# Dense FFN down projection rewritten as one level of Strassen-Winograd: seven block products, with operand combinations on VectorE and a staged recombination into the residual

A Trainium2 kernel in raw Bass, reviewed for correctness before it was run.

## The reference

~~~python
import jax, jax.numpy as jnp
from jax import lax
import numpy as np
D_MODEL = 1024
BATCH = 1
SEQ = 256
DEPTH = 2
N_EVEN = (DEPTH + 1) // 2
N_ODD = DEPTH // 2
HEAD_DIM = 64
N_HEADS = D_MODEL // HEAD_DIM
N_KV_HEADS = 4
GROUP = N_HEADS // N_KV_HEADS
Q_WIDTH = N_HEADS * HEAD_DIM
KV_WIDTH = N_KV_HEADS * HEAD_DIM
QKV_WIDTH = Q_WIDTH + 2 * KV_WIDTH
WINDOW = 128
BLOCK = 128
NEG_INF = -1e30
POOL_WINDOWS = (2, 4, 8, 16)
N_POOL_GROUPS = len(POOL_WINDOWS)
POOL_GROUP_DIM = D_MODEL // N_POOL_GROUPS
D_FF = 2816
N_EXPERTS = 8
TOP_K = 2
D_FF_EXPERT = 3584
RMS_EPS = 1e-5
kernel_name = "hybrid_swa_sink_alibi_pool_moe_trunk"
def rms_norm(x, gain):
    xf = x.astype(jnp.float32)
    y = xf * lax.rsqrt(jnp.mean(xf * xf, axis=-1, keepdims=True) + RMS_EPS)
    return (y * gain.astype(jnp.float32)).astype(x.dtype)
def alibi_slopes(n_heads):
    return jnp.exp2(-8.0 * jnp.arange(1, n_heads + 1, dtype=jnp.float32) / n_heads)
def swiglu(h, w_gate, w_up, w_down):
    return (jax.nn.silu(h @ w_gate) * (h @ w_up)) @ w_down
def sliding_window_attention(h, w_qkv, sinks, w_o):
    B, S, _ = h.shape
    nb = S // BLOCK
    qkv = h @ w_qkv
    q, k, v = jnp.split(qkv, [Q_WIDTH, Q_WIDTH + KV_WIDTH], axis=-1)
    q = q.reshape(B, nb, BLOCK, N_KV_HEADS, GROUP, HEAD_DIM)
    k = k.reshape(B, nb, BLOCK, N_KV_HEADS, HEAD_DIM)
    v = v.reshape(B, nb, BLOCK, N_KV_HEADS, HEAD_DIM)
    def with_prev(t):
        prev = jnp.pad(t[:, :-1], ((0, 0), (1, 0), (0, 0), (0, 0), (0, 0)))
        return jnp.concatenate([prev, t], axis=2)
    kb, vb = with_prev(k), with_prev(v)
    s = jnp.einsum('bnqhgd,bnkhd->bhgnqk', q, kb,
                   preferred_element_type=jnp.float32) * (HEAD_DIM ** -0.5)
    blk = jnp.arange(nb)[:, None, None] * BLOCK
    q_pos = blk + jnp.arange(BLOCK)[None, :, None]
    k_pos = blk - BLOCK + jnp.arange(2 * BLOCK)[None, None, :]
    dist = q_pos - k_pos
    valid = (dist >= 0) & (dist < WINDOW) & (k_pos >= 0)
    slopes = alibi_slopes(N_HEADS).reshape(N_KV_HEADS, GROUP)
    bias = -slopes[:, :, None, None, None] * dist.astype(jnp.float32)[None, None]
    s = jnp.where(valid[None, None, None], s + bias[None], NEG_INF)
    sink = jnp.broadcast_to(sinks.astype(jnp.float32).reshape(1, N_KV_HEADS, GROUP, 1, 1, 1),
                            s.shape[:-1] + (1,))
    p = jax.nn.softmax(jnp.concatenate([s, sink], axis=-1), axis=-1)[..., :-1]
    o = jnp.einsum('bhgnqk,bnkhd->bnqhgd', p.astype(vb.dtype), vb)
    return o.reshape(B, S, Q_WIDTH) @ w_o
def pooling_mixer(h, w_pool, scale):
    B, S, D = h.shape
    groups = jnp.split(h, N_POOL_GROUPS, axis=-1)
    count = jnp.arange(1, S + 1, dtype=jnp.float32)[None, :, None]
    outs = []
    for g, w in zip(groups, POOL_WINDOWS):
        gf = g.astype(jnp.float32)
        c = lax.cumsum(gf, axis=1)
        lower = jnp.pad(c[:, :S - w], ((0, 0), (w, 0), (0, 0)))
        mean = (c - lower) / jnp.minimum(count, float(w))
        outs.append((mean - gf).astype(h.dtype))
    p = jnp.stack(outs, axis=2)
    y = jnp.einsum('bsgc,gcd->bsgd', p, w_pool).reshape(B, S, D)
    return y * scale
def moe_swiglu(h, w_router, w_gate, w_up, w_down):
    B, S, D = h.shape
    t = h.reshape(B * S, D)
    logits = jnp.dot(t, w_router, preferred_element_type=jnp.float32)
    top_val, top_idx = lax.top_k(logits, TOP_K)
    gates = jax.nn.softmax(top_val, axis=-1)
    combine = jnp.sum(jax.nn.one_hot(top_idx, N_EXPERTS, dtype=jnp.float32)
                      * gates[..., None], axis=1).astype(t.dtype)
    out = jnp.zeros_like(t)
    for e in range(N_EXPERTS):
        out = out + combine[:, e:e + 1] * swiglu(t, w_gate[e], w_up[e], w_down[e])
    return out.reshape(B, S, D)
def setup_inputs(seed: int = 0) -> dict:
    key = jax.random.key(seed)
    ks = jax.random.split(key, 24)
    f32 = jnp.float32
    nrm = lambda k, shape, scale: jax.random.normal(k, shape, f32) * scale
    gain = lambda k, shape: 1.0 + 0.05 * jax.random.normal(k, shape, f32)
    return {
        "x": jax.random.normal(ks[0], (BATCH, SEQ, D_MODEL), f32),
        "attn_norm": gain(ks[1], (N_EVEN, D_MODEL)),
        "attn_w_qkv": nrm(ks[2], (N_EVEN, D_MODEL, QKV_WIDTH), D_MODEL ** -0.5),
        "attn_sinks": nrm(ks[3], (N_EVEN, N_HEADS), 0.5),
        "attn_w_o": nrm(ks[4], (N_EVEN, Q_WIDTH, D_MODEL), Q_WIDTH ** -0.5),
        "ffn_norm": gain(ks[5], (N_EVEN, D_MODEL)),
        "ffn_w_gate": nrm(ks[6], (N_EVEN, D_MODEL, D_FF), D_MODEL ** -0.5),
        "ffn_w_up": nrm(ks[7], (N_EVEN, D_MODEL, D_FF), D_MODEL ** -0.5),
        "ffn_w_down": nrm(ks[8], (N_EVEN, D_FF, D_MODEL), D_FF ** -0.5),
        "pool_norm": gain(ks[9], (N_ODD, D_MODEL)),
        "pool_w": nrm(ks[10], (N_ODD, N_POOL_GROUPS, POOL_GROUP_DIM, POOL_GROUP_DIM), POOL_GROUP_DIM ** -0.5),
        "pool_scale": gain(ks[11], (N_ODD, D_MODEL)),
        "moe_norm": gain(ks[12], (N_ODD, D_MODEL)),
        "moe_w_router": nrm(ks[13], (N_ODD, D_MODEL, N_EXPERTS), D_MODEL ** -0.5),
        "moe_w_gate": nrm(ks[14], (N_ODD, N_EXPERTS, D_MODEL, D_FF_EXPERT), D_MODEL ** -0.5),
        "moe_w_up": nrm(ks[15], (N_ODD, N_EXPERTS, D_MODEL, D_FF_EXPERT), D_MODEL ** -0.5),
        "moe_w_down": nrm(ks[16], (N_ODD, N_EXPERTS, D_FF_EXPERT, D_MODEL), D_FF_EXPERT ** -0.5),
        "final_norm": gain(ks[17], (D_MODEL,)),
    }
def reference(x, attn_norm, attn_w_qkv, attn_sinks, attn_w_o,
              ffn_norm, ffn_w_gate, ffn_w_up, ffn_w_down,
              pool_norm, pool_w, pool_scale,
              moe_norm, moe_w_router, moe_w_gate, moe_w_up, moe_w_down,
              final_norm):
    for i in range(DEPTH):
        j = i // 2
        if i % 2 == 0:
            x = x + sliding_window_attention(rms_norm(x, attn_norm[j]), attn_w_qkv[j],
                                             attn_sinks[j], attn_w_o[j])
            x = x + swiglu(rms_norm(x, ffn_norm[j]), ffn_w_gate[j], ffn_w_up[j], ffn_w_down[j])
        else:
            x = x + pooling_mixer(rms_norm(x, pool_norm[j]), pool_w[j], pool_scale[j])
            x = x + moe_swiglu(rms_norm(x, moe_norm[j]), moe_w_router[j],
                               moe_w_gate[j], moe_w_up[j], moe_w_down[j])
    return rms_norm(x, final_norm)
_drawn_inputs = setup_inputs
def setup_inputs(seed=0):
    import zlib
    import numpy as np
    out = dict(_drawn_inputs(seed))
    spreads = {}
    factors = {}
    for name, (base, spread) in spreads.items():
        noise = np.random.default_rng([zlib.crc32(name.encode()), seed]).standard_normal(out[name].shape)
        drawn = base * np.exp(spread * noise) if base else spread * noise
        out[name] = __import__('jax').numpy.asarray(drawn.astype(out[name].dtype))
    for name, factor in factors.items():
        out[name] = (out[name] * factor).astype(out[name].dtype)
    return out
~~~

## The kernel before

This version passed the check below.

Parts that the change does not touch are left out, as marked.

~~~python
from contextlib import ExitStack
import concourse.bass as bass
from concourse import mybir
F32 = mybir.dt.float32
I32 = mybir.dt.int32
U32 = mybir.dt.uint32
ALU = mybir.AluOpType
ACT = mybir.ActivationFunctionType
AX_X = mybir.AxisListType.X
P = 128
BANK = 512
D, S, T = 1024, 256, 2
KD = D // P
HD, NH, NKV = 64, 16, 4
QW, KVW = NH * HD, NKV * HD
F0 = 2816
NE, FE = 8, 3584
EPS = 1e-5
WINDOWS = (2, 4, 8, 16)
FAR = 2.56e32
SLOTS = 6
LEAD_SLOTS = 4
SLOT = 7168
FFN_TILES = (6, 6, 5, 5)
NFT = sum(FFN_TILES)
FH = FE // 2
FJ = FH // 4
NI = FH // P
ID = NI // 2
BASE, EXT = 64, 32
CAP = BASE + EXT
ROUNDS = -(-S // CAP)
NIT = ROUNDS * NE
C_QKV, C_WO, C_FFN = 0, 3, 5
C_POOL = C_FFN + 12
C_MOE = C_POOL + 1
PER_IT = 12
MOE_SLOT = (4, 5, 2, 3, 0, 1)
assert NFT * P == F0 and PER_IT % SLOTS == 0 and ID * D == SLOT and KD * 2 * FJ == SLOT
UNITS = ((0, 0), (0, 1), (1, 0), (1, 1))
HTR_BANK = (0, 1, 4, 5)
def batches_of(u):
    sizes = [2 * (n + 1) for _, n in UNITS]
    first = sum(sizes[:u])
    pairs = [(b, kt) for b in range(2) for kt in ((1,) if UNITS[u][1] == 0 else (0, 1))]
    return [(first + i, b, kt) for i, (b, kt) in enumerate(pairs)]
class Steps:
    def __init__(self, eng, sem):
        self.eng, self.sem, self.n, self.loop = eng, sem, 0, 0
    def step(self, ins):
        ins.then_inc(self.sem, 1)
        self.n += 1
    def wait(self):
        self.eng.wait_ge(self.sem, self.n + self.loop)
    def link(self, ins):
        self.step(ins)
        self.wait()
def trunk_kernel(nc, x, norm_gains, attn_w_qkv, attn_sinks, attn_w_o, ffn_w_gate, ffn_w_up,
                 ffn_w_down, pool_w, pool_scale, moe_w_router, moe_w_gate,
                 moe_w_up, moe_w_down, final_norm, out):
    with ExitStack() as ctx:
        def sb(name, shape, dt=F32):
            return ctx.enter_context(nc.sbuf_tensor(name, shape, dt))
        def sem(name):
            return ctx.enter_context(nc.semaphore(name))
        bank = [ctx.enter_context(nc.psum_tensor(f"bank{i}", [P, BANK], F32)) for i in range(8)]
# ... lines 67 to 80 left out
        rstd = sb("rstd", [P, T])
        def part(t, at, *shape):
            n = 1
            for d in shape:
                n *= d
            v = t[:, at:at + n]
            if len(shape) == 2:
                v = v.rearrange("p (a b) -> p a b", a=shape[0])
            elif len(shape) == 3:
                v = v.rearrange("p (a b c) -> p a b c", a=shape[0], b=shape[1])
            elif len(shape) == 4:
                v = v.rearrange("p (a b c d) -> p a b c d", a=shape[0], b=shape[1], c=shape[2])
            return v
        prob = [part(ring[4], 2048 * u, 2, 4, 2 * P) for u in range(2)]
        pT = part(ring[4], 4096, 2, 2, 4, P)
        kT = part(ring[4], 6144, 2, S)
        vv = part(ring[4], 6656, T, KVW)
        hT = part(ring[5], 0, KD, S)
        qT = part(ring[5], 2048, 8, S)
        oT = part(ring[5], 4096, 8, S)
        dist = part(ring[5], 6144, 2 * P)
        iota_w = part(ring[5], 6400, 2 * P)
        iota_i = part(ring[5], 6656, 2 * P).bitcast(I32)
        aT = part(arena, 0, NFT, S)
        silu0 = part(arena, 5632, 2, S)
        band = part(arena, 6144, 4, S + P)
        poolT = part(arena, 0, KD, S)
        rT = part(arena, 2048, KD, S)
        scale_b = part(ring[1], 4096, D)
        upper = part(arena, 4096, P)
        ones = part(arena, 4096 + P, P)
        xg = part(arena, 0, KD, 2 * CAP)
        hid = part(arena, KD * 2 * CAP, FH)
        hg = part(arena, KD * 2 * CAP, NI, P)
        hidx = part(arena, KD * 2 * CAP + FH, FH)
        hgx = part(arena, KD * 2 * CAP + FH, NI, BASE)
        at = KD * 2 * CAP + 2 * FH
        sil = part(arena, at, 2, FJ)
        silx = part(arena, at + 2 * FJ, FJ)
        y = part(arena, at + 3 * FJ, 2, BANK)
        sc = part(arena, at + 3 * FJ + 2 * BANK, 4, P)
        assert at + 3 * FJ + 3 * BANK == 8000
        final_b = part(ring[4], 0, D)
        disp = sb("disp", [P, T, 2 * CAP])
        dispw = sb("dispw", [P, T, 2 * P])
# ... lines 126 to 141 left out
        OVER, COL = NIT + 2, NIT + 3
# ... lines 143 to 164 left out
        nrm_ready = sem("nrm_ready")
        x_ready = sem("x_ready")
        tr_done = sem("tr_done")
        hT_ready = sem("hT_ready")
        qkv_done = sem("qkv_done")
        q_ready = sem("q_ready")
        kv_ready = sem("kv_ready")
        s_done = sem("s_done")
        s_read = sem("s_read")
        negm_ready = sem("negm_ready")
        exp_done = sem("exp_done")
        prob_ready = sem("prob_ready")
        pt_done = sem("pt_done")
        pt_ready = sem("pt_ready")
        pv_done = sem("pv_done")
        o_ready = sem("o_ready")
        proj_done = sem("proj_done")
        gu_done = sem("gu_done")
        silu_ready = sem("silu_ready")
        a_ready = sem("a_ready")
        down0_done = sem("down0_done")
        pooled = sem("pooled")
        poolT_ready = sem("poolT_ready")
        router_ready = sem("router_ready")
        mixh_done = sem("mixh_done")
        xh_ready = sem("xh_ready")
        rT_ready = sem("rT_ready")
        mix_done = sem("mix_done")
        logits_done = sem("logits_done")
        mask_ready = sem("mask_ready")
        gap_ready = sem("gap_ready")
        rank_done = sem("rank_done")
        flags_ready = sem("flags_ready")
        disp_ready = sem("disp_ready")
        dispw_ready = sem("dispw_ready")
        gather_done = sem("gather_done")
# ... lines 201 to 230 left out
        def out_rows(t):
            return ring[5][:, t * D:t * D + D]
        def cols(i, a, w):
            return ring[i][:, 0:a * w].rearrange("p (a w) -> p a w", a=a)
        def piece(w, at, a, n):
            return w[at:at + P * a * n].rearrange("(p a n) -> p a n", p=P, a=a)
        stream = []
        for c in (2, 0, 1):
            stream.append((cols(len(stream) % LEAD_SLOTS, KD, BANK), attn_w_qkv[c]))
        for m in range(2):
            stream.append((cols(len(stream) % LEAD_SLOTS, 4, D), attn_w_o[m]))
        f = 0
        for n in FFN_TILES:
            for w in (ffn_w_gate, ffn_w_up):
                stream.append((cols(len(stream) % LEAD_SLOTS, KD, n * P), piece(w, f * P * D, KD, n * P)))
            f += n
        f = 0
        for n in FFN_TILES:
            stream.append((cols(len(stream) % LEAD_SLOTS, n, D), piece(ffn_w_down, f * P * D, n, D)))
            f += n
        stream.append((cols(len(stream) % LEAD_SLOTS, KD, 2 * P), pool_w))
        assert len(stream) == C_MOE
        landed = [0] * SLOTS
        ready_at = []
        for n in range(C_MOE):
            landed[n % LEAD_SLOTS] += 32 if n == C_POOL else 16
            ready_at.append((n % LEAD_SLOTS, landed[n % LEAD_SLOTS]))
        tiles = [sum(FFN_TILES[:j + 1]) for j in range(4)]
        read_by = [(qkv_done, 2), (qkv_done, 4), (qkv_done, 6), (proj_done, 1), (proj_done, 3)]
        read_by += [(gu_done, tiles[j]) for j in range(4) for _ in range(2)]
        read_by += [(down0_done, 1), (down0_done, 2), (down0_done, 3), (down0_done, 5), (mix_done, 2)]
        assert len(read_by) == C_MOE
        def moe_slot(c):
            return MOE_SLOT[c % SLOTS]
        def moe_full(it, c):
            return landed[moe_slot(c)] + 32 * it + 16 * (c // SLOTS + 1)
        block = ctx.enter_context(nc.Block())
        @block.sync
        def _(sp):
            xt = x[0].rearrange("(t p) d -> t p d", p=P)
            sp.dma_start(xres[:, 0, :], xt[0]).then_inc(x_in[0], 16)
            sp.dma_start(gains[:, :], norm_gains).then_inc(gains_in, 16)
            sp.dma_start(xres[:, 1, :], xt[1]).then_inc(x_in[1], 16)
            kv, kv_src = stream[C_QKV]
            sp.dma_start(kv[:, 0:KD // 2, :], kv_src[:, 0:KD // 2, :]).then_inc(kv_half, 16)
            sp.dma_start(kv[:, KD // 2:KD, :], kv_src[:, KD // 2:KD, :]).then_inc(full[0], 16)
            sp.wait_ge(full[0], 16)
            def load_chunk(it, e, c):
                s = moe_slot(c)
                if c < 8:
                    w = (moe_w_up if c % 2 else moe_w_gate)[bass.ds(e, 1), c // 2]
                else:
                    w = moe_w_down[bass.ds(e, 1), c - 8]
                sp.dma_start(ring[s][:, :], w.rearrange("o p n -> (o p) n")).then_inc(full[s], 16)
            for n, (dst, src) in list(enumerate(stream))[1:]:
                if n == 2:
                    sp.dma_start(sinks_b[:, :], attn_sinks[0:1, :].broadcast_to([P, NH])).then_inc(bcast_in, 16)
                    sp.dma_start(router[:, :, :],
                                 moe_w_router[0].rearrange("(k p) e -> p k e", p=P)).then_inc(bcast_in, 16)
                if n >= LEAD_SLOTS:
                    sp.wait_ge(*read_by[n - LEAD_SLOTS])
                if n == C_FFN + 6:
                    sp.wait_ge(x_ready, T)
                    load_chunk(0, 0, 0)
                if n == C_POOL - 1:
                    load_chunk(0, 0, 1)
                if n == C_POOL:
                    sp.dma_start(scale_b, pool_scale[0:1, :].broadcast_to([P, D])).then_inc(full[n % LEAD_SLOTS], 16)
                sp.dma_start(dst, src).then_inc(full[n % LEAD_SLOTS], 16)
            def load_expert(it, e, first=False):
                for c in range(2 if first else 0, PER_IT):
                    if c >= SLOTS:
                        b = c - SLOTS
                        sp.wait_ge(up_done if b % 2 else gate_done, 4 * it + b // 2 + 1)
                        sp.wait_ge(upx_done if b % 2 else gatex_done, 4 * it + b // 2 + 1)
                    elif first:
                        sp.wait_ge(*read_by[C_MOE - SLOTS + c])
                    elif c < 2:
                        sp.wait_ge(up_done if c else gate_done, 4 * it)
                        sp.wait_ge(upx_done if c else gatex_done, 4 * it)
                    else:
                        sp.wait_ge(down_done, 4 * it + c - 5)
                        sp.wait_ge(downx_done, 4 * it + c - 5)
                    load_chunk(it, e, c)
            load_expert(0, 0, first=True)
            sp.wait_ge(flags_ready, 1)
            for it in range(1, NE):
# ... lines 318 to 336 left out
        def _(pool):
            own = Steps(pool, pool_step)
            def select(t, pattern, base, mult, op, fill):
                own.link(nc.gpsimd.affine_select(out=t, in_=t, compare_op=op, fill=fill, base=base,
                                                 pattern=pattern, channel_multiplier=mult))
            own.step(nc.gpsimd.memset(eps_t[:, :], EPS))
            own.link(nc.gpsimd.memset(ident[:, :], 0.0))
            nc.gpsimd.affine_select(out=ident[:, :], in_=ident[:, :], compare_op=ALU.not_equal, fill=1.0,
                                    base=0, pattern=[[-1, P]], channel_multiplier=1).then_inc(ident_ready, 1)
            pool.wait_ge(ident_ready, 1)
            own.link(nc.gpsimd.iota(iota_i, pattern=[[-1, 2 * P]], base=P, channel_multiplier=1))
            own.link(nc.gpsimd.tensor_copy(dist[:, :], iota_i))
# ... lines 349 to 354 left out
            for b in (0, P + BASE):
                own.link(nc.gpsimd.tensor_copy(slot_id[:, b:b + BASE], iota_f[:, 0:BASE]))
            for b in range(BASE, P + BASE, EXT):
                own.link(nc.gpsimd.tensor_copy(slot_id[:, b:b + EXT], iota_f[:, BASE:CAP]))
            own.link(nc.gpsimd.memset(flagf[:, :], 0.0))
            nc.gpsimd.memset(flagf[:, COL + NIT:COL + NIT + 1], float(NIT)).then_inc(const_ready, 1)
            pool.wait_ge(band_counts, 1)
            for g, w in enumerate(WINDOWS):
                b0 = band[:, g, 0:S]
                b1 = band[:, g, S:S + P]
                for b, n in ((b0, S), (b1, P)):
                    select(b, [[1, n]], 0, -1, ALU.is_ge, 0.0)
                    select(b, [[-1, n]], w - 1, 1, ALU.is_ge, 0.0)
                    own.link(nc.gpsimd.tensor_tensor(b[:, 0:P], b[:, 0:P], ident[:, :], ALU.subtract))
            nc.gpsimd.memset(slot[:, :, NIT:NIT + 1], -1.0).then_inc(band_ready, 1)
            pool.wait_ge(down0_done, 5)
            own.step(nc.gpsimd.memset(ones, 1.0))
            own.link(nc.gpsimd.memset(upper, 1.0))
            nc.gpsimd.affine_select(out=upper, in_=upper, compare_op=ALU.is_gt, fill=0.0, base=0,
                                    pattern=[[1, P]], channel_multiplier=-1).then_inc(tri_ready, 1)
            nc.gpsimd.memset(comb[:, :, NIT:NIT + 1], 0.0).then_inc(zeros_ready, 1)
            for done, n in ((y_ready, 2), (yx_ready, 2), (sc_ready, 1), (ctr_done, 1), (scat_done, 4), (xadd_done, 8)):
                pool.sem_inc(done, n)
        @block.scalar
        def _(act):
            own = Steps(act, act_step)
            def preload(func):
                own.wait()
                own.step(nc.scalar.activation(warm[:, :], eps_t[:, :], func))
            act.wait_ge(ident_ready, 1)
            own.step(nc.scalar.activation(warm[:, :], eps_t[:, :], ACT.Sqrt))
            def norm(q, t):
                if q == 0:
                    act.wait_ge(x_in[t], 16)
                else:
                    act.wait_ge(x_ready, T * (q - 1) + t + 1)
                own.link(nc.scalar.activation(nrm[:, t, :], xres[:, t, :], ACT.Square,
                                              accum_out=ssq[:, t:t + 1]))
                nc.scalar.activation(std[:, t:t + 1], ssq[:, t:t + 1], ACT.Sqrt, bias=eps_t[:, 0:1],
# ... lines 394 to 396 left out
            def queries(m):
                for i in (2 * m, 2 * m + 1):
                    act.wait_ge(qkv_done, i + 3)
                    nc.scalar.activation(qT[:, 2 * i:2 * i + 2, :],
                                         bank[4 + i][:, :].rearrange("p (a s) -> p a s", a=2),
                                         ACT.Copy, scale=HD ** -0.5).then_inc(q_ready, 1)
            queries(0)
            preload(ACT.Exp)
# ... lines 405 to 412 left out
            def keep_pT(u):
                if u >= 1:
                    act.wait_ge(pv_done, u)
                for bt, b, kt in batches_of(u):
                    act.wait_ge(pt_done, bt + 1)
                    nc.scalar.activation(pT[:, b, kt, :, :],
                                         bank[4 + bt % 2][:, :].rearrange("p (i q) -> p i q", i=4),
                                         ACT.Copy).then_inc(pt_ready, 1)
            def keep_o(u, m, n):
                act.wait_ge(pv_done, u + 1)
                nc.scalar.activation(oT[:, 4 * m:4 * m + 4, n * P:n * P + P],
                                     bank[6 + u % 2][:, :].rearrange("p (i q) -> p i q", i=4),
                                     ACT.Copy).then_inc(o_ready, 1)
            for u, (m, n) in enumerate(UNITS):
                if u % 2 == 0:
                    exps(u, UNITS[u][1])
                    exps(u + 1, UNITS[u + 1][1])
                keep_pT(u)
                if u == 0:
                    queries(1)
                keep_o(u, m, n)
            preload(ACT.Sqrt)
            for t in range(T):
                norm(1, t)
            preload(ACT.Silu)
            for u in range(NFT):
                act.wait_ge(gu_done, u + 1)
                if u >= 2:
                    act.wait_ge(a_ready, u - 1)
                nc.scalar.activation(silu0[:, u % 2, :], bank[u % 4][:, 0:S], ACT.Silu).then_inc(silu_ready, 1)
            preload(ACT.Sqrt)
            for t in range(T):
                norm(2, t)
            for t in range(T):
                norm(3, t)
                for kh in range(2):
                    act.wait_ge(tr_done, 4 * T + 2 * t + kh + 1)
                    nc.scalar.activation(rT[:, 4 * kh:4 * kh + 4, t * P:t * P + P],
                                         bank[2 * t + kh][:, :].rearrange("p (k s) -> p k s", k=4),
                                         ACT.Copy).then_inc(rT_ready, 1)
            preload(ACT.Exp)
            act.wait_ge(gap_ready, 1)
            nc.scalar.activation(gate2[:, :, 1], gate2[:, :, 0], ACT.Exp).then_inc(egate_ready, 1)
            preload(ACT.Silu)
            act.wait_ge(flags_ready, 1)
            def flag(at):
                one = flags[0:1, at:at + 1] if isinstance(at, int) else flags[0:1, bass.ds(at, 1)]
                return act.value_load(one, min_val=0, max_val=1)
            def expert(it):
                ext = flag(it + 1)
                for j in range(4):
# ... lines 464 to 468 left out
                    with act.If(ext > 0):
# ... lines 470 to 472 left out
                        nc.scalar.activation(silx[0:64, :], bank[4][64:128, 0:FJ],
                                             ACT.Copy).then_inc(oddg_ready, 1)
                        act.wait_ge(gatex_ready, 4 * it + j + 1)
                        nc.scalar.activation(silx[0:64, :], silx[0:64, :],
                                             ACT.Silu).then_inc(silx_ready, 1)
                        act.wait_ge(upx_done, 4 * it + j + 1)
                        nc.scalar.activation(hidx[0:64, j * FJ:j * FJ + FJ], bank[5][64:128, 0:FJ],
                                             ACT.Copy).then_inc(oddu_ready, 1)
                    with act.Else():
                        act.sem_inc(oddg_ready, 1)
                        act.sem_inc(silx_ready, 1)
                        act.sem_inc(oddu_ready, 1)
                for b in (0, 2):
                    act.wait_ge(htr_done, 4 * it + b + 1)
                    i, n = 4 * b, min(4, NI - 4 * b)
                    nc.scalar.activation(hg[:, i:i + n, :],
                                         bank[HTR_BANK[b]][:, 0:n * P].rearrange("p (i s) -> p i s", i=n),
                                         ACT.Copy).then_inc(hgA_ready, 1)
                with act.If(ext > 0):
                    act.wait_ge(hxtr_done, 2 * it + 1)
                    nc.scalar.activation(hgx[:, 0:7, :],
                                         bank[6][:, 0:7 * 64].rearrange("p (i s) -> p i s", i=7),
                                         ACT.Copy).then_inc(hgxA_ready, 1)
                with act.Else():
                    act.sem_inc(hgxA_ready, 1)
                act.wait_ge(ctr_done, it + 2)
                nc.scalar.activation(sc[:, :, :], bank[4][:, :].rearrange("p (a q) -> p a q", a=4),
                                     ACT.Copy).then_inc(sc_ready, 1)
                act.wait_ge(down_done, 4 * it + 4)
                nc.scalar.activation(y[0:64, 0, :], bank[2][0:64, :], ACT.Copy).then_inc(y_ready, 1)
            for it in range(NE):
                expert(it)
# ... lines 505 to 517 left out
        def _(dve):
            own = Steps(dve, dve_step)
            def norm(q, t):
                dve.wait_ge(std_ready, T * q + t + 1)
                own.link(nc.vector.reciprocal(rstd[:, t:t + 1], std[:, t:t + 1]))
                nc.vector.tensor_scalar(nrm[:, t, :], xres[:, t, :], rstd[:, t:t + 1], None,
                                        ALU.mult).then_inc(nrm_ready, 1)
            def gained(dst, src, gi, n):
                g = gains[:, gi:gi + n].rearrange("p (k o) -> p k o", o=1)
                return nc.vector.tensor_tensor(dst, src, g.broadcast_to([P, n, dst.shape[2]]), ALU.mult)
            def keep_hT(t, gi, banks, first, to=hT):
                for kh in range(2):
                    n = 2 * t + kh
                    dve.wait_ge(tr_done, first + n + 1)
                    gained(to[:, 4 * kh:4 * kh + 4, t * P:t * P + P],
                           bank[banks + n][:, :].rearrange("p (k s) -> p k s", k=4),
                           gi + 4 * kh, 4).then_inc(hT_ready, 1)
            def add_x(t, banks, wait, value):
                dve.wait_ge(wait, value)
                for h in range(2):
# ... lines 538 to 541 left out
                    else:
                        own.wait()
                        ins.then_inc(x_ready, 1)
            norm(0, 0)
            norm(0, 1)
# ... lines 547 to 563 left out
            def scores(u, m, n):
# ... lines 565 to 569 left out
                for h in range(8):
                    slope = 2.0 ** (-8.0 * (8 * m + h + 1) / NH)
                    ins = nc.vector.scalar_tensor_tensor(
                        out=pr[:, h // 4, h % 4, w0:], in0=dist[:, w0:], scalar=-slope,
                        in1=bank[h // 2][:, (h % 2) * 2 * P + w0:(h % 2 + 1) * 2 * P],
                        op0=ALU.mult, op1=ALU.add)
                    if h < 7:
                        own.step(ins)
                    else:
                        ins.then_inc(s_read, 1)
                own.wait()
                dve.wait_ge(s_read, u + 1)
                nm, es, sk = negm[:, u % 2, :], esink[:, u % 2, :], sinks_b[:, 8 * m:8 * m + 8]
                own.link(nc.vector.reduce_max(nm, pr[:, :, :, w0:].rearrange("p b i k -> p (b i) k"), axis=AX_X))
                own.link(nc.vector.tensor_tensor(nm, nm, sk, ALU.max))
                own.link(nc.vector.tensor_scalar(nm, nm, -1.0, None, ALU.mult))
                nc.vector.tensor_tensor(es, sk, nm, ALU.add).then_inc(negm_ready, 1)
            def normalise(u, n):
                w0 = P if n == 0 else 0
                dve.wait_ge(exp_done, u + 1)
                rd = rden[:, u % 2, :]
                own.link(nc.vector.tensor_tensor(rd, rsum[:, u % 2, :], esink[:, u % 2, :], ALU.add))
                own.link(nc.vector.reciprocal(rd, rd))
                pr = prob[u % 2][:, :, :, w0:].rearrange("p b i k -> p (b i) k")
                r = rd.rearrange("p (h o) -> p h o", o=1).broadcast_to([P, 8, 2 * P - w0])
                nc.vector.tensor_tensor(pr, pr, r, ALU.mult).then_inc(prob_ready, 1)
            for u in (0, 2):
                scores(u, *UNITS[u])
                scores(u + 1, *UNITS[u + 1])
                normalise(u, UNITS[u][1])
                normalise(u + 1, UNITS[u + 1][1])
            for t in range(T):
                add_x(t, 0, proj_done, t + 2)
                norm(1, t)
                keep_hT(t, KD, 4, 2 * T)
            for u in range(NFT):
                dve.wait_ge(silu_ready, u + 1)
                nc.vector.tensor_tensor(aT[:, u, :], bank[u % 4][:, S:2 * S], silu0[:, u % 2, :],
                                        ALU.mult).then_inc(a_ready, 1)
            dve.wait_ge(full[ready_at[C_POOL][0]], ready_at[C_POOL][1])
            maps = stream[C_POOL][0].rearrange("p (g k) c -> p g k c", k=2)
            for k in range(2):
                own.step(nc.vector.tensor_tensor(maps[:, :, k, :], maps[:, :, k, :],
                                                 scale_b.rearrange("p (g c) -> p g c", g=4), ALU.mult))
            own.wait()
            dve.sem_inc(pw_scaled, 1)
            def keep_poolT(t):
                for kh in range(2):
                    dve.wait_ge(pooled, 2 * t + kh + 1)
                    gained(poolT[:, 4 * kh:4 * kh + 4, t * P:t * P + P],
                           bank[2 * t + kh][:, :].rearrange("p (k s) -> p k s", k=4),
                           2 * KD + 4 * kh, 4).then_inc(poolT_ready, 1)
            add_x(0, 4, down0_done, 4)
            norm(2, 0)
            add_x(1, 4, down0_done, 5)
            keep_poolT(0)
            norm(2, 1)
            keep_poolT(1)
            def add_mix(t, h):
                dve.wait_ge(mix_done if h else mixh_done, t + 1)
                xs = xres[:, t, h * BANK:h * BANK + BANK]
                if h:
                    dve.wait_ge(xh_ready, t + 1)
                nc.vector.tensor_tensor(xs, bank[4 + 2 * t + h][:, :], xs,
                                        ALU.add).then_inc(x_ready if h else xh_ready, 1)
            add_mix(0, 0)
            add_mix(0, 1)
            add_mix(1, 0)
            norm(3, 0)
            add_mix(1, 1)
# ... lines 640 to 642 left out
            for t in range(T):
# ... lines 644 to 650 left out
                nc.vector.tensor_tensor(mask[:, t, :], pick[:, t, 0, :], pick[:, t, 1, :],
                                        ALU.add).then_inc(mask_ready, 1)
            dve.wait_ge(mask_ready, 2)
            dve.wait_ge(rank_done, 1)
            own.link(nc.vector.scalar_tensor_tensor(
                out=slot[:, :, 0:NE], in0=bank[0][:, 0:T * NE].rearrange("p (t e) -> p t e", t=T),
                scalar=1000.0, in1=mask[:, :, :], op0=ALU.add, op1=ALU.mult))
            own.link(nc.vector.tensor_scalar(slot[:, :, 0:NE], slot[:, :, 0:NE], -1000.0, None, ALU.add))
            def flag(at, top=1):
# ... lines 660 to 680 left out
            def scattered(n, t, banks=6):
                for h in range(2):
                    dve.wait_ge(scat_done, 2 * (n * T + t) + h + 1)
                    hs = slice(h * BANK, h * BANK + BANK)
                    nc.vector.tensor_tensor(xres[:, t, hs], bank[banks + h][:, :], xres[:, t, hs],
                                            ALU.add).then_inc(xadd_done, 1)
            dispatch(0, 0)
            own.link(nc.vector.tensor_tensor(gate2[:, :, 0], top[:, :, 1], top[:, :, 0], ALU.subtract))
# ... lines 689 to 728 left out
            def expert(it, looped=False):
# ... lines 730 to 737 left out
                for j in range(4):
# ... lines 739 to 743 left out
                    with dve.If(ext > 0):
                        dve.wait_ge(oddg_ready, 4 * it + j + 1)
                        nc.vector.tensor_tensor(silx[0:64, :], bank[4][0:64, 0:FJ], silx[0:64, :],
                                                ALU.add).then_inc(gatex_ready, 1)
                        dve.wait_ge(oddu_ready, 4 * it + j + 1)
                        nc.vector.tensor_tensor(hidx[0:64, js], bank[5][0:64, 0:FJ], hidx[0:64, js],
                                                ALU.add).then_inc(upx_ready, 1)
                        dve.wait_ge(silx_ready, 4 * it + j + 1)
                        dve.wait_ge(upx_ready, 4 * it + j + 1)
# ... lines 753 to 814 left out
            with dve.Else():
                final(NE, 0)
            dve.wait_ge(x_ready, 3 * T + 1)
            dve.wait_ge(final_in, 16)
            own.step(nc.vector.tensor_tensor(out_rows(0), xres[:, 0, :], final_b, ALU.mult))
            with dve.If(over > 0):
                final(NIT, 1)
            with dve.Else():
                final(NE, 1)
            dve.wait_ge(x_ready, 3 * T + 2)
            for t in range(T):
                if t == 1:
# ... lines 827 to 834 left out
        def _(pe):
            mm = nc.tensor.matmul
            def chunk_landed(n):
                pe.wait_ge(full[ready_at[n][0]], ready_at[n][1])
            def transposes(q, banks, ts=range(T)):
                for t in ts:
# ... lines 841 to 953 left out
            def unit(u, ts):
                j = next(i for i in range(4) if u < tiles[i])
                f = (u - tiles[j] + FFN_TILES[j]) * P
                for half in range(2):
                    w = stream[C_FFN + 2 * j + half][0]
                    for k in range(KD):
                        last = mm(bank[u % 4][:, half * S + ts.start:half * S + ts.stop], w[:, k, f:f + P],
                                  hT[:, k, ts], start=k == 0, stop=k == KD - 1)
                return last
            chunk_landed(C_FFN)
            chunk_landed(C_FFN + 1)
            pe.wait_ge(x_ready, 1)
            pe.wait_ge(hT_ready, 2 * T + 2)
            for u in range(2):
                if u == 1:
                    transposes(1, 4, (1,))
                unit(u, slice(0, P))
            pe.wait_ge(hT_ready, 4 * T)
            for u in range(2):
                unit(u, slice(P, S)).then_inc(gu_done, 1)
            for u in range(2, NFT):
                if u in tiles:
                    c = C_FFN + 2 * tiles.index(u) + 2
                    chunk_landed(c)
                    chunk_landed(c + 1)
                if u >= 4:
                    pe.wait_ge(a_ready, u - 3)
                unit(u, slice(0, S)).then_inc(gu_done, 1)
            u = 0
            for j, n in enumerate(FFN_TILES):
                pe.wait_ge(a_ready, tiles[j])
                c = C_FFN + 8 + j
                chunk_landed(c)
                w = stream[c][0]
                order = [(t, f) for f in range(n) for t in range(T)]
                if j == 3:
                    order.sort()
                for t, f in order:
                    for h in range(2):
                        last = mm(bank[4 + 2 * t + h][:, :], aT[:, u + f, t * P:t * P + P],
                                  w[:, f, h * BANK:h * BANK + BANK], start=u + f == 0, stop=u + f == NFT - 1)
                    if j == 3 and f == n - 1 and t == 0:
                        last.then_inc(down0_done, 1)
                last.then_inc(down0_done, 1)
                u += n
            def pool_mix(t, src):
                for kh in range(2):
                    for k in range(4):
                        c = 4 * kh + k
                        b0 = S if src == 1 else t * P
                        last = mm(bank[2 * t + kh][:, k * P:k * P + P], nrm[:, src, c * P:c * P + P],
                                  band[:, c // 2, b0:b0 + P], start=src == 0 and k == 0,
                                  stop=src == t and k == 3)
                    if src == t:
                        last.then_inc(pooled, 1)
            def keep_busy(n):
                for _ in range(n):
                    nc.tensor.transpose(bank[7][:, 0:P], ident[:, :], ident[:, :])
            pe.wait_ge(nrm_ready, 2 * T + 1)
            pe.wait_ge(band_ready, 1)
# ... lines 1014 to 1017 left out
            pe.wait_ge(pw_scaled, 1)
            w = stream[C_POOL][0]
            def map_groups(t, half):
                pe.wait_ge(poolT_ready, 2 * t + half + 1)
                for g in (2 * half, 2 * half + 1):
                    for k in range(2):
                        last = mm(bank[4 + 2 * t + half][:, (g % 2) * 2 * P:(g % 2 + 1) * 2 * P],
                                  poolT[:, 2 * g + k, t * P:t * P + P], w[:, 2 * g + k, :],
                                  start=k == 0, stop=k == 1)
                last.then_inc(mix_done if half else mixh_done, 1)
            def raw_transposes(t):
                for kh in range(2):
                    if kh == 0:
                        pe.wait_ge(xh_ready, t + 1)
                    else:
                        pe.wait_ge(x_ready, 2 * T + t + 1)
                    for k in range(4):
                        c = (4 * kh + k) * P
# ... lines 1036 to 1062 left out
            pe.wait_ge(mask_ready, 2)
            mm(bank[0][:, NE:2 * NE], upper[:, :], mask[:, 1, :], start=False, stop=True).then_inc(rank_done, 1)
            mm(bank[1][:, 0:NE], ones[:, :], mask[:, 0, :], start=True, stop=False)
            mm(bank[1][:, 0:NE], ones[:, :], mask[:, 1, :], start=False, stop=True).then_inc(rank_done, 1)
            keep_busy(4)
            def gather(e, side):
# ... lines 1069 to 1104 left out
            def gate_up(it, j, ext, looped):
# ... lines 1106 to 1119 left out
                for up in range(2):
                    c = 2 * j + up
                    pe.wait_ge(full[moe_slot(c)], moe_full(it, c))
                    if j >= 2:
                        pe.wait_ge(hid_ready if up else sil_ready, 4 * it + j - 1)
# ... lines 1125 to 1157 left out
            def expert(it, extp, ext, looped=False):
# ... lines 1159 to 1204 left out
                for d in range(4):
                    c = 8 + d
                    if d == 1:
# ... lines 1208 to 1214 left out
                        last.then_inc(ctr_done, 1)
                    pe.wait_ge(full[moe_slot(c)], moe_full(it, c))
                    w = cols(moe_slot(c), ID, D)
                    half, i0 = d // 2, (d % 2) * ID
# ... lines 1219 to 1271 left out
_INS = ["x", "norm_gains", "attn_w_qkv", "attn_sinks", "attn_w_o", "ffn_w_gate", "ffn_w_up",
        "ffn_w_down", "pool_w", "pool_scale", "moe_w_router", "moe_w_gate",
        "moe_w_up", "moe_w_down", "final_norm"]
_NORMS = ("attn_norm", "ffn_norm", "pool_norm", "moe_norm")
# ... lines 1276 to 1293 left out
def kernel(**inputs):
# ... lines 1295 to 1300 left out
    for name in _INS:
        a = np.ascontiguousarray(laid[name])
        arrays[name] = a
        args.append(nc.dram_tensor(name, a.shape, mybir.dt.from_np(a.dtype), kind="ExternalInput").ap())
    args.append(nc.dram_tensor("out", (1, S, D), F32, kind="ExternalOutput").ap())
# ... lines 1306 to 1309 left out
~~~

## The change

The down projection of the first FFN multiplies a 256-token activation by a 2816 x 1024 weight. The change treats each pair of 128-row feature tiles as a 2 x 2 block product and does seven matmuls of N=512 per pair in place of eight. VectorE forms the sums and differences in dead SBUF regions. TensorE accumulates the seven products over eleven pairs in seven PSUM banks, streaming the first eight pairs and finishing the last three product by product. The residual additions and the next norm can then start while the later products are still running.

~~~diff
--- before.py
+++ after.py
@@ -22,8 +22,13 @@
 LEAD_SLOTS = 4
 SLOT = 7168
 FFN_TILES = (6, 6, 5, 5)
 NFT = sum(FFN_TILES)
+PAIRS = NFT // 2
+STREAMED = 8
+PRODUCTS = ("a11 b11", "s2 t2", "a12 b21", "s1 t1", "s4 b22", "s3 t3", "a22 t4")
+PRODUCT_BANK = (4, 5, 2, 3, 0, 6, 7)
+STREAM_ORDER = (0, 1, 5, 6, 2, 3, 4)
 FH = FE // 2
 FJ = FH // 4
 NI = FH // P
 ID = NI // 2
@@ -103,8 +108,11 @@
         iota_i = part(ring[5], 6656, 2 * P).bitcast(I32)
         aT = part(arena, 0, NFT, S)
         silu0 = part(arena, 5632, 2, S)
         band = part(arena, 6144, 4, S + P)
+        usum = part(arena, 5632, BANK)
+        spare = [part(ring[5], 2048, 1920), part(ring[5], 3968, 1920),
+                 nrm[:, :, :].rearrange("p t d -> p (t d)")[:, 0:1920], part(ring[5], 0, 1920)]
         poolT = part(arena, 0, KD, S)
         rT = part(arena, 2048, KD, S)
         scale_b = part(ring[1], 4096, D)
         upper = part(arena, 4096, P)
@@ -181,9 +189,12 @@
         proj_done = sem("proj_done")
         gu_done = sem("gu_done")
         silu_ready = sem("silu_ready")
         a_ready = sem("a_ready")
-        down0_done = sem("down0_done")
+        comb_ready = sem("comb_ready")
+        pair_done = sem("pair_done")
+        prod_done = sem("prod_done")
+        usum_ready = sem("usum_ready")
         pooled = sem("pooled")
         poolT_ready = sem("poolT_ready")
         router_ready = sem("router_ready")
         mixh_done = sem("mixh_done")
@@ -257,10 +268,23 @@
             ready_at.append((n % LEAD_SLOTS, landed[n % LEAD_SLOTS]))
         tiles = [sum(FFN_TILES[:j + 1]) for j in range(4)]
         read_by = [(qkv_done, 2), (qkv_done, 4), (qkv_done, 6), (proj_done, 1), (proj_done, 3)]
         read_by += [(gu_done, tiles[j]) for j in range(4) for _ in range(2)]
-        read_by += [(down0_done, 1), (down0_done, 2), (down0_done, 3), (down0_done, 5), (mix_done, 2)]
+        read_by += [(pair_done, 3), (pair_done, 6), (prod_done, 7), (prod_done, 7), (mix_done, 2)]
         assert len(read_by) == C_MOE
+        def down_tile(f):
+            j = next(i for i in range(4) if f < tiles[i])
+            return C_FFN + 8 + j, stream[C_FFN + 8 + j][0][:, f - tiles[j] + FFN_TILES[j], :]
+        def pair_blocks(p):
+            f0, f1 = 2 * p, 2 * p + 1
+            w0, w1 = down_tile(f0)[1], down_tile(f1)[1]
+            v = spare[3 if p == STREAMED else p % 3]
+            blk = {"a11": aT[:, f0, 0:P], "a21": aT[:, f0, P:S], "a12": aT[:, f1, 0:P], "a22": aT[:, f1, P:S],
+                   "b11": w0[:, 0:BANK], "b12": w0[:, BANK:D], "b21": w1[:, 0:BANK], "b22": w1[:, BANK:D],
+                   "t1": v[:, 0:BANK], "t2": v[:, BANK:2 * BANK], "t4": v[:, 2 * BANK:3 * BANK],
+                   "s1": v[:, 1536:1664], "s2": v[:, 1664:1792], "s4": v[:, 1792:1920]}
+            blk["s3"], blk["t3"] = blk["a21"], blk["b12"]
+            return blk
         def moe_slot(c):
             return MOE_SLOT[c % SLOTS]
         def moe_full(it, c):
             return landed[moe_slot(c)] + 32 * it + 16 * (c // SLOTS + 1)
@@ -291,16 +315,16 @@
                     sp.wait_ge(*read_by[n - LEAD_SLOTS])
                 if n == C_FFN + 6:
                     sp.wait_ge(x_ready, T)
                     load_chunk(0, 0, 0)
-                if n == C_POOL - 1:
-                    load_chunk(0, 0, 1)
                 if n == C_POOL:
                     sp.dma_start(scale_b, pool_scale[0:1, :].broadcast_to([P, D])).then_inc(full[n % LEAD_SLOTS], 16)
                 sp.dma_start(dst, src).then_inc(full[n % LEAD_SLOTS], 16)
             def load_expert(it, e, first=False):
-                for c in range(2 if first else 0, PER_IT):
-                    if c >= SLOTS:
+                for c in (2, 1, *range(3, PER_IT)) if first else range(PER_IT):
+                    if first and c == 1:
+                        sp.wait_ge(prod_done, 7)
+                    elif c >= SLOTS:
                         b = c - SLOTS
                         sp.wait_ge(up_done if b % 2 else gate_done, 4 * it + b // 2 + 1)
                         sp.wait_ge(upx_done if b % 2 else gatex_done, 4 * it + b // 2 + 1)
                     elif first:
@@ -366,9 +390,9 @@
                     select(b, [[1, n]], 0, -1, ALU.is_ge, 0.0)
                     select(b, [[-1, n]], w - 1, 1, ALU.is_ge, 0.0)
                     own.link(nc.gpsimd.tensor_tensor(b[:, 0:P], b[:, 0:P], ident[:, :], ALU.subtract))
             nc.gpsimd.memset(slot[:, :, NIT:NIT + 1], -1.0).then_inc(band_ready, 1)
-            pool.wait_ge(down0_done, 5)
+            pool.wait_ge(prod_done, 7)
             own.step(nc.gpsimd.memset(ones, 1.0))
             own.link(nc.gpsimd.memset(upper, 1.0))
             nc.gpsimd.affine_select(out=upper, in_=upper, compare_op=ALU.is_gt, fill=0.0, base=0,
                                     pattern=[[1, P]], channel_multiplier=-1).then_inc(tri_ready, 1)
@@ -440,8 +464,11 @@
                 if u >= 2:
                     act.wait_ge(a_ready, u - 1)
                 nc.scalar.activation(silu0[:, u % 2, :], bank[u % 4][:, 0:S], ACT.Silu).then_inc(silu_ready, 1)
             preload(ACT.Sqrt)
+            act.wait_ge(prod_done, 1)
+            act.wait_ge(a_ready, NFT)
+            nc.scalar.activation(usum[:, :], bank[PRODUCT_BANK[0]][:, :], ACT.Copy).then_inc(usum_ready, 1)
             for t in range(T):
                 norm(2, t)
             for t in range(T):
                 norm(3, t)
@@ -601,12 +628,35 @@
             for t in range(T):
                 add_x(t, 0, proj_done, t + 2)
                 norm(1, t)
                 keep_hT(t, KD, 4, 2 * T)
+            def combine(p):
+                b = pair_blocks(p)
+                for f in (2 * p, 2 * p + 1):
+                    n = down_tile(f)[0]
+                    dve.wait_ge(full[ready_at[n][0]], ready_at[n][1])
+                dve.wait_ge(a_ready, 2 * p + 2)
+                if p == STREAMED:
+                    dve.wait_ge(gu_done, NFT)
+                elif p >= 3:
+                    dve.wait_ge(pair_done, p - 2)
+                own.step(nc.vector.tensor_tensor(b["t1"], b["b12"], b["b11"], ALU.subtract))
+                own.link(nc.vector.tensor_tensor(b["s1"], b["a21"], b["a22"], ALU.add))
+                own.step(nc.vector.tensor_tensor(b["t2"], b["b22"], b["t1"], ALU.subtract))
+                own.link(nc.vector.tensor_tensor(b["s2"], b["s1"], b["a11"], ALU.subtract))
+                own.step(nc.vector.tensor_tensor(b["t4"], b["b21"], b["t2"], ALU.subtract))
+                own.step(nc.vector.tensor_tensor(b["s4"], b["a12"], b["s2"], ALU.subtract))
+                own.step(nc.vector.tensor_tensor(b["t3"], b["b22"], b["b12"], ALU.subtract))
+                own.link(nc.vector.tensor_tensor(b["s3"], b["a11"], b["a21"], ALU.subtract))
+                dve.sem_inc(comb_ready, 1)
             for u in range(NFT):
                 dve.wait_ge(silu_ready, u + 1)
                 nc.vector.tensor_tensor(aT[:, u, :], bank[u % 4][:, S:2 * S], silu0[:, u % 2, :],
                                         ALU.mult).then_inc(a_ready, 1)
+                if u >= NFT - 3:
+                    combine(u - NFT + 3)
+            for p in range(3, PAIRS):
+                combine(p)
             dve.wait_ge(full[ready_at[C_POOL][0]], ready_at[C_POOL][1])
             maps = stream[C_POOL][0].rearrange("p (g k) c -> p g k c", k=2)
             for k in range(2):
                 own.step(nc.vector.tensor_tensor(maps[:, :, k, :], maps[:, :, k, :],
@@ -618,11 +668,33 @@
                     dve.wait_ge(pooled, 2 * t + kh + 1)
                     gained(poolT[:, 4 * kh:4 * kh + 4, t * P:t * P + P],
                            bank[2 * t + kh][:, :].rearrange("p (k s) -> p k s", k=4),
                            2 * KD + 4 * kh, 4).then_inc(poolT_ready, 1)
-            add_x(0, 4, down0_done, 4)
+            def product(i):
+                return bank[PRODUCT_BANK[i]][:, :]
+            def add_to(dst, src):
+                return nc.vector.tensor_tensor(dst, src, dst, ALU.add)
+            xq = [xres[:, t, h * BANK:h * BANK + BANK] for t in range(T) for h in range(2)]
+            dve.wait_ge(prod_done, 1)
+            own.step(add_to(xq[0], product(0)))
+            dve.wait_ge(prod_done, 2)
+            dve.wait_ge(usum_ready, 1)
+            own.link(add_to(usum, product(1)))
+            own.step(add_to(xq[1], usum))
+            dve.wait_ge(prod_done, 3)
+            own.link(add_to(xq[0], product(2)))
+            dve.wait_ge(prod_done, 4)
+            own.step(add_to(xq[1], product(3)))
+            own.link(add_to(xq[3], product(3)))
+            dve.wait_ge(prod_done, 5)
+            add_to(xq[1], product(4)).then_inc(x_ready, 1)
             norm(2, 0)
-            add_x(1, 4, down0_done, 5)
+            dve.wait_ge(prod_done, 6)
+            own.link(add_to(usum, product(5)))
+            own.step(add_to(xq[2], usum))
+            own.link(add_to(xq[3], usum))
+            dve.wait_ge(prod_done, 7)
+            add_to(xq[2], product(6)).then_inc(x_ready, 1)
             keep_poolT(0)
             norm(2, 1)
             keep_poolT(1)
             def add_mix(t, h):
@@ -978,25 +1050,29 @@
                     chunk_landed(c + 1)
                 if u >= 4:
                     pe.wait_ge(a_ready, u - 3)
                 unit(u, slice(0, S)).then_inc(gu_done, 1)
-            u = 0
-            for j, n in enumerate(FFN_TILES):
-                pe.wait_ge(a_ready, tiles[j])
-                c = C_FFN + 8 + j
-                chunk_landed(c)
-                w = stream[c][0]
-                order = [(t, f) for f in range(n) for t in range(T)]
-                if j == 3:
-                    order.sort()
-                for t, f in order:
-                    for h in range(2):
-                        last = mm(bank[4 + 2 * t + h][:, :], aT[:, u + f, t * P:t * P + P],
-                                  w[:, f, h * BANK:h * BANK + BANK], start=u + f == 0, stop=u + f == NFT - 1)
-                    if j == 3 and f == n - 1 and t == 0:
-                        last.then_inc(down0_done, 1)
-                last.then_inc(down0_done, 1)
-                u += n
+            def multiply(p, i):
+                b = pair_blocks(p)
+                lhs, rhs = PRODUCTS[i].split()
+                return mm(bank[PRODUCT_BANK[i]][:, :], b[lhs], b[rhs], start=p == 0, stop=p == PAIRS - 1)
+            def combined(p):
+                for f in (2 * p, 2 * p + 1):
+                    chunk_landed(down_tile(f)[0])
+                pe.wait_ge(comb_ready, p + 1)
+            for p in range(STREAMED):
+                combined(p)
+                for i in STREAM_ORDER:
+                    if p == 0 and i in (2, 3, 4):
+                        pe.wait_ge(a_ready, NFT - 1 if i == 4 else NFT - 2)
+                    last = multiply(p, i)
+                last.then_inc(pair_done, 1)
+            for p in range(STREAMED, PAIRS):
+                combined(p)
+            for i in range(len(PRODUCTS)):
+                for p in range(STREAMED, PAIRS):
+                    last = multiply(p, i)
+                last.then_inc(prod_done, 1)
             def pool_mix(t, src):
                 for kh in range(2):
                     for k in range(4):
                         c = 4 * kh + k
~~~

## The check

The check is the build for the chip, then a run in the instruction-level simulator with its race detector on. The run must end, and the outputs must be finite and agree with the reference within bounds. The ways it can end:

A. it passes
B. a data race: two accesses to the same memory (SBUF, PSUM or DRAM) that nothing orders, a PSUM bank conflict among them
C. a semaphore race: a wait that different increments can meet, or an increment or clear that is not ordered with a wait and can change what the wait sees
D. deadlock or hang: instructions wait on each other for ever, whether the build finds the cycle, the simulator stops, or the run times out
E. NaN or inf turns up in an output or on the way
F. wrong values: finite, but they differ from the reference by more than the check allows
G. a read of memory that was never written or still holds another tile's data, or an access out of bounds
H. the build refuses the kernel: no space, an operand or instruction that the hardware rules do not allow, or a check of the builder such as low-precision accumulation
I. the chip stops the program with an error

## The review, before the run

**Algebra.** S1=A21+A22, S2=S1-A11, S3=A11-A21, S4=A12-S2. T1=B12-B11, T2=B22-T1, T3=B22-B12, T4=B21-T2.
- C11 = P0+P2.
- C12 = P0+P1+P3+P4.
- C21 = P0+P1+P5+P6.
- C22 = P0+P1+P5+P3.

The additions into `xq[0..3]` match these with the right signs. One level in fp32 costs little accuracy.

**`combine` on VectorE.** T3 overwrites `b12` and S3 overwrites `a21`. Their last raw reads (T1, S1) are covered by the first `own.link`. T2/S2 and T4/S4 each follow a link. `dve.sem_inc(comb_ready, 1)` comes after a full wait. TensorE never reads raw `a21` or `b12`.

**Spare regions.**
- spare[0] and spare[1] (ring[5] 2048..5888) cover qT and most of oT, which are dead once VectorE has waited `proj_done` 3.
- spare[2] is `nrm`, free after `tr_done`. It is used by pairs 2 and 5 only.
- Pair 8 takes spare[3], which is hT, after `dve.wait_ge(gu_done, NFT)`. ScalarE's norm(2, 0) can therefore write `nrm` while products 5 and 6 still run.
- Reuse waits `pair_done, p - 2`. Pair 9 needs 7 (pair 6 done) and pair 10 needs 8 (pair 7 done). Eight increments exist.

**Weight slots.**
- Chunk 13 holds pairs 0-2 and is freed at `pair_done` 3.
- Chunk 14 holds pairs 3-5 and is freed at 6.
- Chunks 15 and 16 hold pairs 6-10, with pair 8 straddling both, and are freed at `prod_done` 7.
- Expert chunk 1 goes to ring[5] and now waits `prod_done` 7. Chunk 0 is still loaded early and is left out of the tuple.

**Deadlock.** combine(0) runs at u=19 and needs chunk 13, issued at `gu_done` 17. TensorE finishes all units before multiplying, and unit 21 needs only `a_ready` 18. combine(3) needs pair 0, which needs `a_ready` 21. VectorE reaches that at u=20. The pool weight waits for `pair_done` 3 and nothing later. No cycle.

**PSUM reuse before the products.** Banks 2, 3 and 0 were last used by units 18, 19 and 20. The waits are `a_ready` 20, 20 and 21. Banks 4-7 were released by `hT_ready` 4T. Each bank carries one group, started at p == 0.

**PSUM reuse after the products.** pool_mix writes banks 0-3 after `nrm_ready` 5. That chains through `x_ready` 3, ScalarE and `std_ready` past the VectorE reads of banks 0, 2 and 3. Bank 1's last reads are covered by combine(10)'s wait on `a_ready` 22. map_groups reaches banks 4-7 after `poolT_ready`, and bank 7's last read is behind `x_ready` 4.

**`usum`.** It lies on silu0. ScalarE waits `a_ready` NFT before writing it, and VectorE waits `usum_ready`. MoE's `sil` reuses the space much later, behind `flags_ready`.

**Counts.** `x_ready` still gains two here (3 and 4). `prod_done` reaches 7 and `comb_ready` 11. GpSimd's memsets over aT wait `prod_done` 7.

**Least trusted place.** ScalarE waits `prod_done` 1 and copies bank 4 into `usum`. VectorE waits the same `prod_done` 1 and runs `own.step(add_to(xq[0], product(0)))` on bank 4. Nothing orders the two. Both are reads, so no data depends on the order. However, the Trainium skill's "PSUM — Partial Sum Buffer" page says two engines touching one bank and quadrant at once collide, reads against reads included. Elsewhere the visible code orders ScalarE and VectorE within a bank, as the FFN does with `silu_ready`. If the detector applies that rule to two reads, this is a bank conflict. If it requires a write, nothing is reported. Waiting `usum_ready` before the first `add_to` would close it.

No other wait, count or index is left open in the visible code.

Chances: A 0.56, B 0.33, C 0.01, D 0.02, E 0.01, F 0.03, G 0.01, H 0.02, I 0.01.

Forecast: A.

## The result

The version failed with a data race.

~~~text
PsumBankConflict: PSUM bank conflict (core 0): Activation READ(bank4) and the earlier DVE READ(bank4) both use PSUM bank 4, partitions 0-31, and nothing orders them: the earlier instruction is DVE instruction #205 and engine Activation is only synchronized with DVE instructions through #202. Two engines may not access one 2048-byte PSUM bank within the same 32-partition quadrant at the same time, reads included and whether or not their bytes overlap (here partitions 0-127 on DVE and 0-127 on Activation): the bank is one single-ported RAM per partition and the hardware does not arbitrate. On trn2 the NEFF runs to completion and NRT reports TRAINIUM_NC_ERROR_TYPE_PSUM_COLLISION (NRT_EXEC_COMPLETED_WITH_ERR, code 1004), a colliding read can return corrupted data and a colliding Activation or DVE write is mostly dropped; measured for every pairing of a PE write, an Activation read or write and a DVE read or write in one block, clean across quadrants and across banks. Order the two with a semaphore wait, or put them on different banks. (neuron-cc's scheduler fences such pairs, in a pass concourse does not run; Tile serializes the accesses to each PSUM bank.)
Prior Instruction I-2307 : DVE TensorTensor wait:S[prod_done]>=1 out=[dt.float32@xres_set:[[2048, 128], [1, 512]]] in=[dt.float32@bank4_set:[[512, 128], [1, 512]], dt.float32@xres_set:[[2048, 128], [1, 512]]] op=AluOpType.add  update:S[dve_step]++1
Current Instruction I-1036 : ACT Activation wait:S[a_ready]>=22 out=[dt.float32@arena_set+5632:[[8000, 128], [1, 512]]] in=[dt.float32@bank4_set:[[512, 128], [1, 512]], 0, 1, 0] func=ActivationFunctionType.Copy  update:S[usum_ready]++1
~~~

## The repair

A later version passed the same check. Against the failing version:

~~~diff
--- before.py
+++ after.py
@@ -668,22 +668,21 @@
                     dve.wait_ge(pooled, 2 * t + kh + 1)
                     gained(poolT[:, 4 * kh:4 * kh + 4, t * P:t * P + P],
                            bank[2 * t + kh][:, :].rearrange("p (k s) -> p k s", k=4),
                            2 * KD + 4 * kh, 4).then_inc(poolT_ready, 1)
             def product(i):
                 return bank[PRODUCT_BANK[i]][:, :]
             def add_to(dst, src):
                 return nc.vector.tensor_tensor(dst, src, dst, ALU.add)
             xq = [xres[:, t, h * BANK:h * BANK + BANK] for t in range(T) for h in range(2)]
-            dve.wait_ge(prod_done, 1)
-            own.step(add_to(xq[0], product(0)))
+            dve.wait_ge(usum_ready, 1)
+            own.link(add_to(xq[0], usum))
             dve.wait_ge(prod_done, 2)
-            dve.wait_ge(usum_ready, 1)
             own.link(add_to(usum, product(1)))
             own.step(add_to(xq[1], usum))
             dve.wait_ge(prod_done, 3)
             own.link(add_to(xq[0], product(2)))
             dve.wait_ge(prod_done, 4)
             own.step(add_to(xq[1], product(3)))
             own.link(add_to(xq[3], product(3)))
             dve.wait_ge(prod_done, 5)
             add_to(xq[1], product(4)).then_inc(x_ready, 1)
~~~

## Why

**The fault.** Product 0 accumulates in bank 4, because `PRODUCT_BANK = (4, 5, 2, 3, 0, 6, 7)`. TensorE announces it once, with `last.then_inc(prod_done, 1)`. Two engines then read that bank on the same signal.

ScalarE runs `act.wait_ge(prod_done, 1)` and `act.wait_ge(a_ready, NFT)`. It then runs `nc.scalar.activation(usum[:, :], bank[PRODUCT_BANK[0]][:, :], ACT.Copy).then_inc(usum_ready, 1)`.

VectorE runs `dve.wait_ge(prod_done, 1)` and then `own.step(add_to(xq[0], product(0)))`. It waits for `usum_ready` only after that add, just before `own.link(add_to(usum, product(1)))`.

**Why nothing orders the two reads.** Both waits order a reader after TensorE, not one reader after the other. `a_ready` at 22 (`NFT`) comes from the last VectorE multiply into `aT`, which precedes the add, so it says nothing about the add. `usum_ready` would tell VectorE that the copy is over, but it is awaited one add too late. VectorE's add increments only `dve_step`, which the visible ScalarE code never awaits before its copy.

**How the message follows.** The tool prints exactly this pair. The DVE instruction is a TensorTensor with `wait:S[prod_done]>=1`, reading `bank4_set` and `xres_set`. The ScalarE instruction is the Copy with `wait:S[a_ready]>=22`, writing `arena_set+5632`, which is `usum`.

ScalarE is "only synchronized with DVE instructions through #202", while the add is #205. That fits the code. TensorE reaches `prod_done` 1 only after `comb_ready` 11, so ScalarE inherits the end of the last `combine`. The two pool-map multiplies then stand between that and the add. This reading assumes that only compute instructions are numbered; the run does not confirm it.

**The repair.** Two changes touch the fault.
- `dve.wait_ge(usum_ready, 1)` replaces `dve.wait_ge(prod_done, 1)` in front of the first add.
- `own.link(add_to(xq[0], usum))` takes product 0 from the SBUF copy. VectorE therefore no longer reads bank 4 at all in this stage.

This is a cure: bank 4 now has one reader here. The value should be unchanged, since `usum` is fp32 and the Copy's printed constants `0, 1, 0` read as bias 0 and scale 1.

The change from `own.step` to `own.link` does not concern the bank. The next instruction, `add_to(usum, product(1))`, overwrites `usum`, which the first add now reads, so VectorE waits for that add first. The later `dve.wait_ge(usum_ready, 1)` disappears because it has moved up. The unchanged definitions of `product`, `add_to` and `xq` have no part in it.

A smaller repair would move the `usum_ready` wait ahead of `add_to(xq[0], product(0))` and leave the source as it was (not run). The copy would then be finished before VectorE read bank 4.

**What is not settled.** The message shows a missing order. It does not show that the two reads overlapped in simulated time, nor whether the output would have been wrong. The repaired version passed with only these lines changed, so nothing else in the change fails this check.

## On a chip

It can do harm on a chip whenever the two reads overlap in time: the Trainium skill's "PSUM — Partial Sum Buffer" page reports status 1004 and mostly wrong data for overlapping ScalarE and VectorE reads of one bank and quadrant, with no arbitration by the hardware. Here that could corrupt `usum` or `xq[0]`, and so the residual. No chip run of this kernel is shown, so how often the two would overlap is not known.

## The review in hindsight

The review found the cause and then chose another letter. It named the two bank-4 reads, the shared `prod_done` 1, the rule that covers reads against reads, and a fix that would order them (not run), yet it forecast A at 0.56 with B at 0.33.

The step that went wrong is the forecast, which put more weight on "If it requires a write, nothing is reported" than on the bank rule. It took the usual definition of a data race as a likely limit of the detector. No line of the kernel supported that. The page it cited gives a hardware rule in which the kind of access does not matter, and the tool message gives the reason: the bank is one single-ported RAM per partition.

The code left no ordering path to look for. VectorE's `usum_ready` wait stands after its first add, and the `prod_done` and `a_ready` waits in front of ScalarE's copy are met without that add. With the suspicion still open and no line to close it, the forecast should have been B.

Nothing in the runs contradicts the rest of the review's checks on the visible code: the repaired version keeps the lines they rest on, apart from the first add, its `prod_done` 1 wait and the moved `usum_ready` wait, and passed.

## What to carry to other kernels

When one semaphore increment releases two engines that both read the same PSUM bank and 32-partition quadrant, treat it as a conflict unless another wait orders the two, even though neither writes: on trn2 reads against reads collide when they overlap in time within a bank and 32-partition quadrant. For each bank and 32-partition quadrant, list every ScalarE and VectorE access, and look for a wait that orders each pair, not just a wait on the TensorE producer. If one engine already copies the bank to SBUF, let the other wait for that copy and read it, and check that the copy is not overwritten before that read is done.
